# A change to a kernel

A Trainium2 kernel in raw Bass. Each change is traced through the code before it is run; then its result is given, and at the end why.

## The inputs

From the reference program:

~~~python
D_MODEL = 1024
BATCH = 1
SEQ = 512
DEPTH = 1
N_META = 16
CHUNK = 128
PAD_FRONT = CHUNK - N_META
D_MIX = D_MODEL
RET_HEADS = 4
RET_DK = D_MIX // 2 // RET_HEADS
RET_DV = D_MIX // 2 // RET_HEADS
MLSTM_HEADS = 4
MLSTM_DH = D_MIX // 2 // MLSTM_HEADS
CONV_K = 5
N_EXPERTS = 16
EC_CAPACITY = 2
D_FF = 128 * ((8 * D_MODEL // 3 + 127) // 128)
ROPE_BASE = 10000.0
EPS = 1e-6
NEG = -1e30
RET_QK = RET_HEADS * RET_DK
RET_V = RET_HEADS * RET_DV
ML_W = MLSTM_HEADS * MLSTM_DH
N_GATES = 4 * MLSTM_HEADS
PROJ_SIZES = (RET_QK, RET_QK, RET_V, RET_V, ML_W, ML_W, ML_W, ML_W, N_GATES)
PROJ_COLS = sum(PROJ_SIZES)
SPLIT_AT = tuple(int(s) for s in np.cumsum(PROJ_SIZES)[:-1])
N_MEM = 256
SSD_D_INNER = D_MODEL
SSD_HEAD_DIM = 64
SSD_HEADS = SSD_D_INNER // SSD_HEAD_DIM
SSD_GROUPS = 4
SSD_HEADS_PER_GROUP = SSD_HEADS // SSD_GROUPS
SSD_STATE = 128
SSD_CONV = 4
SSD_CHUNK = 128
SSD_CONV_DIM = SSD_D_INNER + 2 * SSD_GROUPS * SSD_STATE
DIL_HEADS_PER_GROUP = 4
def setup_inputs(seed=0):
    out = dict(first_inputs(seed))
    for name, value in second_inputs(seed + 1).items():
        if name != "x":
            out[name + "_2"] = value
    return out
def setup_inputs(seed=0):
    import zlib
    import numpy as np
    out = dict(_drawn_inputs(seed))
    spreads = {}
    factors = {'conv_b': 3.337,
     'dil_q_norm_w_2': 6.268,
     'dil_k_norm_w_2': 6.015,
     'mem_norm_w_2': 5.351,
     'mem_q_norm_w_2': 7.268,
     'mem_k_norm_w_2': 5.875,
     'ssd_conv_b_2': 8.0,
     'ssd_d_2': 8.0,
     'ssd_norm_w_2': 5.457,
     'norm_ffn_w_2': 3.942}
    for name, (base, spread) in spreads.items():
        noise = np.random.default_rng([zlib.crc32(name.encode()), seed]).standard_normal(out[name].shape)
        drawn = base * np.exp(spread * noise) if base else spread * noise
        out[name] = jnp.asarray(drawn.astype(out[name].dtype))
    for name, factor in factors.items():
        out[name] = (out[name] * factor).astype(out[name].dtype)
    return out
~~~

## The kernel

This version passes the check below. Parts that the changes do not touch are left out, as marked.

~~~python
from contextlib import ExitStack, contextmanager
import concourse.bass as bass
from concourse import mybir
ALU = mybir.AluOpType
ACT = mybir.ActivationFunctionType
F32 = mybir.dt.float32
I32 = mybir.dt.int32
U32 = mybir.dt.uint32
F32R = mybir.dt.float32r
AX_X = mybir.AxisListType.X
P = 128
D = 1024
KD = D // P
SEQ = 512
META = 16
TOK = SEQ + META
# ... lines 17 to 19 left out
NT = SEQ // P
# ... lines 21 to 49 left out
    def ps(self, name, shape, dt=F32):
        return self.stack.enter_context(self.nc.psum_tensor(f"{self.name}_{name}", shape, dt))
# ... lines 52 to 55 left out
    before = nc.snapshot_sems()
# ... lines 57 to 79 left out
def normalise(nc, name, x, tiles, gain_col, ident, xT, gain_row=None, kept=None):
    n_tiles = len(tiles)
    split = isinstance(xT, tuple)
    with Stage(nc, name) as st:
# ... lines 84 to 98 left out
        def part(buf, n):
# ... lines 100 to 104 left out
        with nc.Block() as block:
            @block.scalar
            def _(act):
# ... lines 108 to 115 left out
                for n in range(n_tiles if split else 0):
# ... lines 117 to 120 left out
                    act.copy(part(xT[0], n), to_split(n)).then_inc(high_done, 1)
            @block.vector
            def _(dve):
# ... lines 124 to 126 left out
                order(dve.tensor_scalar(ssq[:, :], ssq[:, :], 1.0 / D, EPS, ALU.mult, ALU.add))
# ... lines 128 to 139 left out
                def evacuate(n):
# ... lines 141 to 143 left out
                    if split:
# ... lines 145 to 147 left out
                        dve.tensor_tensor(part(xT[1], n), to_split(n), part(xT[0], n).bitcast(F32),
                                          ALU.subtract).then_inc(evac_done, 1)
                    elif kept is None:
                        dve.tensor_tensor(part(xT, n), turned_of(n), gain, ALU.mult).then_inc(evac_done, 1)
                    else:
                        dve.tensor_copy(part(xT, n), turned_of(n)).then_inc(evac_done, 1)
# ... lines 154 to 174 left out
        self.col, self.rows, self.parts, self.tokens, self.after = col, rows, parts, tokens, after
# ... lines 176 to 179 left out
def added_chunks(w, source, x, tiles):
    return [(w[:, :, n * 256:(n + 1) * 256], source, token_jobs(
        tiles, 256, lambda nc, i, r, ps, n=n: nc.vector.tensor_tensor(
            x[:r, i, n * 256:(n + 1) * 256], x[:r, i, n * 256:(n + 1) * 256], ps, ALU.add), "dve"))
# ... lines 184 to 277 left out
    def __init__(self, nc, st, name, chunks, banks=3, wide=256, k_max=KD):
        self.nc, self.chunks, self.banks = nc, chunks, banks
        self.jobs = [(c, job) for c, (_, _, js) in enumerate(chunks) for job in js]
        self.first, self.last = {}, {}
# ... lines 282 to 429 left out
def split_of(st, name, shape, side="left"):
# ... lines 431 to 445 left out
def head_norm(dve, order, act_sem, dve_sem, y, tiles, stats, moments, inv):
# ... lines 447 to 451 left out
    order(dve.tensor_scalar(inv[:, :], moments[:, :, 1], EPS, None, ALU.add))
# ... lines 453 to 460 left out
def retention(nc, io, rqk, rv, rg, y):
    scale = float(P) ** -0.5
    n_t = len(ALL_TILES)
    with Stage(nc, "ret") as st:
# ... lines 465 to 481 left out
        mixed = st.ps("mixed", [P, 4, 512])
        landed, rot_half, rotated, abs_done, soft_done, arg_done = (
            st.sem(s) for s in ("landed", "rot_half", "rotated", "abs_done", "soft_done", "arg_done"))
        exp_done, decay_ready, scored, weighted_ready, mix_done, mix_out = (
            st.sem(s) for s in ("exp_done", "decay_ready", "scored", "weighted_ready", "mix_done", "mix_out"))
        var_ready, root_ready, dve_order, act_order = (
            st.sem(s) for s in ("var_ready", "root_ready", "dve_order", "act_order"))
        with nc.Block() as block:
# ... lines 490 to 498 left out
            def _(act):
# ... lines 500 to 508 left out
                for h in range(HEADS):
                    act.wait_ge(arg_done, h + 1)
                    act.activation(arg[:, :], arg[:, :], ACT.Exp).then_inc(exp_done, 1)
                    for n, (i, rows, _) in enumerate(ALL_TILES):
                        m = h * n_t + n
                        act.wait_ge(mix_done, m + 1)
                        act.copy(y[:rows, i, h * P:(h + 1) * P], mixed[:rows, m % 4, 0:P]).then_inc(mix_out, 1)
# ... lines 516 to 518 left out
            def _(dve):
# ... lines 520 to 522 left out
                for g in range(2):
# ... lines 524 to 528 left out
                    dve.tensor_tensor(x, x, swapped[:, :, :], ALU.add).then_inc(rotated, 1)
# ... lines 530 to 533 left out
                for h in range(HEADS):
                    order(dve.tensor_scalar(arg[:, :], ahead[:, :], lg[:, h:h + 1], None, ALU.mult))
                    dve.scalar_tensor_tensor(arg[:, :], behind[:, :], lg[:, HEADS + h:HEADS + h + 1], arg[:, :],
                                             ALU.mult, ALU.add).then_inc(arg_done, 1)
# ... lines 538 to 542 left out
                    for n, (_, rows, col) in enumerate(ALL_TILES):
                        m = h * n_t + n
                        dve.wait_ge(scored, m + 1)
                        if h >= 2:
                            dve.wait_ge(mix_done, n_t * (h - 1))
# ... lines 548 to 553 left out
                dve.wait_ge(mix_out, n_t * HEADS)
# ... lines 555 to 559 left out
            def _(pe):
                pe.wait_ge(rotated, 2)
                for h in range(HEADS):
# ... lines 563 to 572 left out
                    for n, (_, rows, col) in enumerate(ALL_TILES):
                        m = h * n_t + n
                        if m >= 4:
                            pe.wait_ge(mix_out, m - 3)
                        for s, (si, srows, _) in enumerate(ALL_TILES):
                            last = pe.matmul(mixed[:rows, m % 4, 0:P], weighted[:srows, h % 2, s, col:col + rows],
                                             rv[:srows, si, h * P:(h + 1) * P],
                                             start=(s == 0), stop=(s == n_t - 1))
                        last.then_inc(mix_done, 1)
def mlstm_gates(nc, io, cols, gates, ident, g_col, exp_col, max_rows, scratch):
    with Stage(nc, "mlg") as st:
# ... lines 584 to 594 left out
        with nc.Block() as block:
            @block.vector
            def _(dve):
                order = InOrder(dve, dve_order)
                order(dve.memset(ones[:, :], 1.0))
                for g in range(4):
                    order(dve.tensor_scalar(gates[:, g, :], gates[:, g, :], cols[:HEADS, first + g:first + g + 1],
                                            None, ALU.add))
# ... lines 603 to 607 left out
                for d in range(2):
                    def way(ap):
                        return ap if d == 0 else ap[:, ::-1]
                    order(dve.tensor_tensor_scan(way(run[:, d, :]), ones[:, :], way(lf[:, d, :]), 0.0,
                                                 ALU.mult, ALU.add))
# ... lines 613 to 615 left out
                    order(dve.tensor_tensor(rows4[:, 2 + d, :], run[:, d, :], top[:, d, :], ALU.add))
# ... lines 617 to 648 left out
def conv_silu(nc, name, padded, n_tiles, taps, tokens, weight, bias, out):
    with Stage(nc, name) as st:
        acc = st.sb("acc", [P, 2, tokens])
        conv_done, silu_done, dve_order = st.sem("conv_done"), st.sem("silu_done"), st.sem("dve_order")
        with nc.Block() as block:
            @block.vector
            def _(dve):
                order = InOrder(dve, dve_order)
                for c in range(n_tiles):
# ... lines 658 to 660 left out
                    order(dve.tensor_scalar(a, padded[:, c, 0:tokens], weight(c, 0), bias(c), ALU.mult, ALU.add))
                    for j in range(1, taps):
                        ins = dve.scalar_tensor_tensor(a, padded[:, c, j:j + tokens], weight(c, j), a,
                                                       ALU.mult, ALU.add)
# ... lines 665 to 682 left out
def mlstm(nc, io, qk, v1, mo, y, g_col, exp_col, max_rows):
# ... lines 684 to 687 left out
    with Stage(nc, "mls") as st:
        raw = st.sb("raw", [P, n_t, TOK])
        arg = st.sb("arg", [P, 3, TOK])
        weight = st.sb("weight", [P, 2, n_t, TOK])
# ... lines 692 to 698 left out
        mixed = st.ps("mixed", [P, 4, 512])
        landed, scored, raw_ready, arg_ready, exp_ready, weight_ready, mix_done, mix_out = (
            st.sem(s) for s in ("landed", "scored", "raw_ready", "arg_ready", "exp_ready", "weight_ready",
                                "mix_done", "mix_out"))
# ... lines 703 to 706 left out
        with nc.Block() as block:
# ... lines 708 to 733 left out
            def _(dve):
# ... lines 735 to 747 left out
                def weigh(p, n):
# ... lines 749 to 753 left out
                    if p >= 2:
                        dve.wait_ge(mix_done, n_t * (p - 1))
                    if n == 0:
                        dve.wait_ge(raw_ready, n_t * (h + 1))
                    order(dve.tensor_tensor(weight[:rows, p % 2, n, lo:hi], arg[:rows, m % 3, lo:hi],
                                            raw[:rows, n, lo:hi], ALU.mult))
                    dve.tensor_tensor(weight[:rows, p % 2, n, col:col + rows],
                                      weight[:rows, p % 2, n, col:col + rows], keep[:rows, d, 0:rows],
                                      ALU.mult).then_inc(weight_ready, 1)
                def take_out(p):
                    h, d = passes[p]
                    for n, (i, rows, _) in enumerate(order_of):
                        m = p * n_t + n
                        dve.wait_ge(mix_done, m + 1)
                        ps = mixed[:rows, m % 4, :]
# ... lines 769 to 776 left out
                        else:
                            ins = dve.scalar_tensor_tensor(out, ps[:, 0:P], c, out, ALU.mult, ALU.add)
                        ins.then_inc(mix_out, 1)
                        dve.wait_ge(mix_out, m + 1)
# ... lines 781 to 796 left out
            def _(pe):
# ... lines 798 to 807 left out
                def mix(p):
                    h, d = passes[p]
                    pe.wait_ge(weight_ready, n_t * (p + 1))
                    for n, (_, rows, col) in enumerate(order_of):
                        m = p * n_t + n
                        if m >= 4:
                            pe.wait_ge(mix_out, m - 3)
                        keys = range(0, n + 1) if d == 0 else range(n, n_t)
                        for s in keys:
                            si, srows, _ = order_of[s]
                            last = pe.matmul(mixed[:rows, m % 4, 0:P + 1],
                                             weight[:srows, p % 2, s, col:col + rows], v1[:srows, si, h, :],
                                             start=(s == keys[0]), stop=(s == keys[-1]))
                        last.then_inc(mix_done, 1)
# ... lines 822 to 827 left out
def turn_rows(nc, name, x, tiles, ident, xT, k_tiles=KD):
    split = isinstance(xT, tuple)
    with Stage(nc, name) as st:
# ... lines 831 to 834 left out
        def part(buf, n):
            _, rows, col = tiles[n]
            return buf[:, :, col:col + rows]
        with nc.Block() as block:
# ... lines 839 to 848 left out
            def _(act):
                for n in range(len(tiles) if split else 0):
                    act.wait_ge(turn_done, n + 1)
                    act.copy(part(xT[0], n), turned_of(n)).then_inc(high_done, 1)
            @block.vector
            def _(dve):
                for n in range(len(tiles)):
                    if split:
                        dve.wait_ge(high_done, n + 1)
                        dve.tensor_tensor(part(xT[1], n), turned_of(n), part(xT[0], n).bitcast(F32),
                                          ALU.subtract).then_inc(taken, 1)
                    else:
                        dve.wait_ge(turn_done, n + 1)
                        dve.tensor_copy(part(xT, n), turned_of(n)).then_inc(taken, 1)
def route(nc, io, h, h_dram, u, u_dram, uT, ident, slot_gate, slot_tok):
    n_t = len(ALL_TILES)
    with Stage(nc, "route") as st:
# ... lines 866 to 879 left out
        with nc.Block() as block:
# ... lines 881 to 909 left out
            def _(dve):
# ... lines 911 to 920 left out
                order(dve.tensor_reduce(total[:, :], logits[:, :, :], AX_X, ALU.add))
# ... lines 922 to 950 left out
def expert_ffn(nc, io, u_dram, slot_gate, slot_tok, ident, h_dram):
# ... lines 952 to 970 left out
    with Stage(nc, "ffn") as st:
# ... lines 972 to 1018 left out
        with nc.Block() as block:
# ... lines 1020 to 1032 left out
            def _(pool):
# ... lines 1034 to 1041 left out
                def store(e):
# ... lines 1043 to 1046 left out
                    pool.indirect_dma_start(h_dram, bass.IndirectOffsetOnAxis(ap=y_rows[:, 0:1], axis=0),
                                            result[:, :], None, compute_op=ALU.add).then_inc(y_added, 16)
# ... lines 1049 to 1299 left out
SSD_HEADS = 16
SSD_HD = D // SSD_HEADS
SSD_GROUPS = 4
SSD_RATIO = SSD_HEADS // SSD_GROUPS
# ... lines 1304 to 1317 left out
OFF_DQ = OFF_DT + SSD_HEADS
# ... lines 1319 to 1331 left out
def rms_groups(nc, name, xs, groups, width, gain, feed=None):
    n = len(xs)
    with Stage(nc, name) as st:
# ... lines 1335 to 1340 left out
        with nc.Block() as block:
# ... lines 1342 to 1354 left out
            def _(dve):
                order = InOrder(dve, dve_order)
                for i in range(n):
                    dve.wait_ge(squared, i + 1)
                    dve.tensor_reduce(ssq[:, i, :], grouped(squares[:, i % 2, :]), AX_X, ALU.add
                                      ).then_inc(summed, 1)
                dve.wait_ge(summed, n)
                order(dve.tensor_scalar(ssq[:, :, :], ssq[:, :, :], 1.0 / width, EPS, ALU.mult, ALU.add))
# ... lines 1363 to 1383 left out
def ssd_prepare(nc, io, cols, dt_raw, xbc, ident, acum_col, xs, x_dt, scratch, x_stored, feed):
    with Stage(nc, "ssp") as st:
        dt = st.sb("dt", [SSD_HEADS, SEQ])
        soft = st.sb("soft", [SSD_HEADS, SEQ])
        acum = st.sb("acum", [SSD_HEADS, SEQ])
        ones = st.sb("ones", [SSD_HEADS, SEQ])
        a = st.sb("a", [SSD_HEADS, 1])
        dt_col = st.sb("dt_col", [P, NT, SSD_HEADS])
        small = st.ps("small", [P, NT, 2, SSD_HEADS])
        turned = st.ps("turned", [P, 2, D])
        abs_done, soft_done, a_done, rows_done, cols_turned, x_turned, x_out, stored, dve_order, act_order = (
            st.sem(s) for s in ("abs_done", "soft_done", "a_done", "rows_done", "cols_turned", "x_turned", "x_out",
                                "stored", "dve_order", "act_order"))
        bias, a_log = COLS_2["dt_bias"][0], COLS_2["a_log"][0]
        with nc.Block() as block:
            @block.vector
            def _(dve):
                order = InOrder(dve, dve_order)
                order(dve.memset(ones[:, :], 1.0))
                order(dve.tensor_scalar(dt_raw[:, :], dt_raw[:, :], cols[:SSD_HEADS, bias:bias + 1], None, ALU.add))
                dve.scalar_tensor_tensor(soft[:, :], dt_raw[:, :], -1.0, dt_raw[:, :], ALU.mult,
                                         ALU.max).then_inc(abs_done, 1)
                dve.wait_ge(soft_done, 1)
                order(dve.scalar_tensor_tensor(dt[:, :], dt_raw[:, :], 0.0, soft[:, :], ALU.max, ALU.add))
                dve.wait_ge(a_done, 1)
                order(dve.tensor_scalar(soft[:, :], dt[:, :], a[:, :], -1.0, ALU.mult, ALU.mult))
                dve.tensor_tensor_scan(acum[:, :], ones[:, :], soft[:, :], 0.0, ALU.mult, ALU.add
                                       ).then_inc(rows_done, 1)
                dve.wait_ge(cols_turned, 1)
                order(dve.tensor_copy(acum_col[:, :, :], small[:, :, 0, :]))
                order(dve.tensor_copy(dt_col[:, :, :], small[:, :, 1, :]))
                dve.wait_ge(x_stored, 16)
                for i in range(NT):
                    dve.wait_ge(x_turned, i + 1)
                    order(dve.tensor_copy(xs[:, i, :], turned[:, i % 2, :]))
                    dve.sem_inc(x_out, 1)
                    order(dve.tensor_tensor(
                        x_dt[:, i, :].rearrange("p (h e) -> p h e", h=SSD_HEADS),
                        xs[:, i, :].rearrange("p (h e) -> p h e", h=SSD_HEADS),
                        dt_col[:, i, :].unsqueeze(2).broadcast_to([P, SSD_HEADS, SSD_HD]), ALU.mult))
                    feed.dve(dve, i, NT)
            @block.scalar
            def _(act):
                order = InOrder(act, act_order)
                act.activation(a[:, :], cols[:SSD_HEADS, a_log:a_log + 1], ACT.Exp).then_inc(a_done, 1)
                act.wait_ge(abs_done, 1)
                order(act.activation(soft[:, :], soft[:, :], ACT.Exp, scale=-1.0))
                act.activation(soft[:, :], soft[:, :], ACT.Ln, bias=1.0).then_inc(soft_done, 1)
                feed.act(act)
            @block.gpsimd
            def _(pool):
                feed.pool(pool)
            @block.tensor
            def _(pe):
                def turn_x(i):
                    if i >= 2:
                        pe.wait_ge(x_out, i - 1)
                    for k in range(KD):
                        last = pe.transpose(turned[:, i % 2, k * P:(k + 1) * P], xbc[:, k, i * P:(i + 1) * P],
                                            ident[:, :])
                    last.then_inc(x_turned, 1)
                turn_x(0)
                turn_x(1)
                feed.pe(pe, 0, 4)
                feed.pe(pe, 1, 4)
                pe.wait_ge(rows_done, 1)
                for i in range(NT):
                    pe.transpose(small[:, i, 0, :], acum[:, i * P:(i + 1) * P], ident[:SSD_HEADS, :SSD_HEADS])
                    last = pe.transpose(small[:, i, 1, :], dt[:, i * P:(i + 1) * P], ident[:SSD_HEADS, :SSD_HEADS])
                last.then_inc(cols_turned, 1)
                feed.pe(pe, 2, 4)
                turn_x(2)
                feed.pe(pe, 3, 4)
                turn_x(3)
            @block.sync
            def _(sp):
                feed.sp(sp, 0, 2)
                sp.wait_ge(rows_done, 1)
                sp.dma_start(scratch, acum[:, :]).then_inc(stored, 16)
                feed.sp(sp, 1, 2)
                sp.wait_ge(stored, 16)
def ssd(nc, io, xbc, acum_dram, acum_col, x_dt, z, y, feed, z_end):
    ring = 2 * SSD_RATIO
    with Stage(nc, "ssd") as st:
        raw = st.sb("raw", [P, NT, SEQ])
        arg = st.sb("arg", [P, 3, SEQ])
        weight = st.sb("weight", [P, 2, NT, SEQ])
# ... lines 1471 to 1477 stand in the diff
        rows_in = [st.sem("rows_in0"), st.sem("rows_in1")]
        with nc.Block() as block:
            @block.sync
            def _(sp):
                def rows_of(group):
                    if group >= 2:
                        sp.wait_ge(arg_ready, NT * SSD_RATIO * (group - 1))
                    for hd in range(group * SSD_RATIO, (group + 1) * SSD_RATIO):
                        sp.dma_start(xbc[:, hd % ring, :], acum_dram[hd:hd + 1, :].partition_broadcast(P)
                                     ).then_inc(rows_in[group % 2], 16)
                rows_of(0)
                sp.dma_start(keep[:, :, :], io["c_keep"]).then_inc(landed, 16)
                sp.dma_start(skip[:, :], io["ssd_d_row"].partition_broadcast(P)).then_inc(landed, 16)
                rows_of(1)
                for p in range(SSD_HEADS):
                    feed.sp(sp, p, SSD_HEADS)
                    if p in (SSD_RATIO, 2 * SSD_RATIO):
                        rows_of(p // SSD_RATIO + 1)
                sp.wait_ge(landed, 32)
            @block.gpsimd
            def _(pool):
                feed.pool(pool)
            @block.scalar
            def _(act):
                for p in range(SSD_HEADS):
                    g = p // SSD_RATIO
                    if p % SSD_RATIO == 0:
                        if p:
                            act.wait_ge(weight_ready, NT * p)
                        for n in range(NT):
                            act.wait_ge(scored, g * NT + n + 1)
                            act.copy(raw[:, n, n * P:], scores[:, (g * NT + n) % 2, n * P:]).then_inc(raw_ready, 1)
                    for n in range(NT):
                        m = p * NT + n
                        act.wait_ge(arg_ready, m + 1)
                        act.activation(arg[:, m % 3, n * P:], arg[:, m % 3, n * P:], ACT.Exp
                                       ).then_inc(exp_ready, 1)
                    feed.act(act, p, SSD_HEADS)
            @block.vector
            def _(dve):
                order = InOrder(dve, dve_order)
                dve.wait_ge(landed, 32)
                def exponents(p, n):
                    m = p * NT + n
                    if m >= 3:
                        dve.wait_ge(weight_ready, m - 2)
                    if n == 0 and p % SSD_RATIO == 0:
                        group = p // SSD_RATIO
                        dve.wait_ge(rows_in[group % 2], 16 * SSD_RATIO * (group // 2 + 1))
                    dve.tensor_scalar(arg[:, m % 3, n * P:], xbc[:, p % ring, n * P:], acum_col[:, n, p:p + 1], 0.0,
                                      ALU.subtract, ALU.min).then_inc(arg_ready, 1)
                def weigh(p, n):
                    m = p * NT + n
                    dve.wait_ge(exp_ready, m + 1)
                    if p >= 2:
                        dve.wait_ge(mix_done, NT * (p - 1))
                    dve.tensor_tensor(weight[:, p % 2, n, n * P:], arg[:, m % 3, n * P:], raw[:, n, n * P:],
# ... lines 1535 to 1545 stand in the diff
                    if p % SSD_RATIO == 0:
                        dve.wait_ge(raw_ready, NT * (p // SSD_RATIO + 1))
                        for n in range(NT):
                            order(dve.tensor_tensor(raw[:, n, n * P:(n + 1) * P], raw[:, n, n * P:(n + 1) * P],
                                                    keep[:, 0, :], ALU.mult))
                    for n in range(NT):
                        if n + 2 < NT:
                            exponents(p, n + 2)
                        weigh(p, n)
                    if p:
# ... lines 1556 to 1562 stand in the diff
            @block.tensor
            def _(pe):
                def score(g):
                    for n in range(NT):
                        m = g * NT + n
                        if m >= 2:
                            pe.wait_ge(raw_ready, m - 1)
                        pe.matmul(scores[:, m % 2, n * P:], xbc[:, KD + g, n * P:(n + 1) * P],
                                  xbc[:, KD + SSD_GROUPS + g, n * P:SEQ], start=True, stop=True
# ... lines 1572 to 1583 stand in the diff
                for p in range(SSD_HEADS):
                    feed.pe(pe, p, SSD_HEADS)
                    if p % SSD_RATIO == SSD_RATIO - 1 and p + 1 < SSD_HEADS:
                        score(p // SSD_RATIO + 1)
                    mix(p)
def rope(nc, io, qk):
    heads = 2 * DIL_HEADS
    two_pi = (6.28125, 0.00193500518798828125, 3.0199159819567e-07)
    magic = 1.5 * 2.0 ** 23
    pi = 3.1415925
    with Stage(nc, "rope") as st:
        pos_i = st.sb("pos_i", [P, NT], I32)
        pos = st.sb("pos", [P, NT])
        inv = st.sb("inv", [P, ROT_HALF])
        ang = st.sb("ang", [P, NT, ROT_HALF])
        turns = st.sb("turns", [P, 2, NT, ROT_HALF])
        rest = st.sb("rest", [P, 2, NT, ROT_HALF])
        a, b, c, d = (st.sb(s, [P, heads, ROT_HALF]) for s in "abcd")
        landed, reduced, sines, dve_order = (st.sem(s) for s in ("landed", "reduced", "sines", "dve_order"))
        with nc.Block() as block:
            @block.sync
            def _(sp):
                sp.dma_start(pos_i[:, :], io["positions"]).then_inc(landed, 16)
                sp.dma_start(inv[:, :], io["c_inv"].partition_broadcast(P)).then_inc(landed, 16)
                sp.wait_ge(landed, 32)
            @block.vector
            def _(dve):
                order = InOrder(dve, dve_order)
                dve.wait_ge(landed, 32)
                order(dve.tensor_copy(pos[:, :], pos_i[:, :]))
                order(dve.tensor_tensor(ang[:, :, :], pos[:, :].unsqueeze(2).broadcast_to([P, NT, ROT_HALF]),
                                        inv[:, :].unsqueeze(1).broadcast_to([P, NT, ROT_HALF]), ALU.mult))
                for w in range(2):
                    t, r = turns[:, w, :, :], rest[:, w, :, :]
                    order(dve.tensor_scalar(t, ang[:, :, :], 0.15915494309189535, 0.25 * w, ALU.mult, ALU.add))
                    order(dve.tensor_scalar(t, t, magic, None, ALU.add))
                    order(dve.tensor_scalar(t, t, magic, None, ALU.subtract))
                    order(dve.scalar_tensor_tensor(r, t, -two_pi[0], ang[:, :, :], ALU.mult, ALU.add))
                    order(dve.scalar_tensor_tensor(r, t, -two_pi[1], r, ALU.mult, ALU.add))
                    order(dve.scalar_tensor_tensor(r, t, -two_pi[2], r, ALU.mult, ALU.add))
                    if w:
                        order(dve.tensor_scalar(r, r, 1.5707963267948966, None, ALU.add))
                    order(dve.tensor_scalar(r, r, pi, -pi, ALU.min, ALU.max))
                dve.sem_inc(reduced, 1)
                dve.wait_ge(sines, 1)
                for i in range(NT):
                    x1, x2 = qk[:, i, :, 0:ROT_HALF], qk[:, i, :, ROT_HALF:ROT]
                    sin = rest[:, 0, i, :].unsqueeze(1).broadcast_to([P, heads, ROT_HALF])
                    cos = rest[:, 1, i, :].unsqueeze(1).broadcast_to([P, heads, ROT_HALF])
                    order(dve.tensor_tensor(a[:, :, :], x1, cos, ALU.mult))
                    order(dve.tensor_tensor(b[:, :, :], x2, sin, ALU.mult))
                    order(dve.tensor_tensor(c[:, :, :], x2, cos, ALU.mult))
                    order(dve.tensor_tensor(d[:, :, :], x1, sin, ALU.mult))
                    order(dve.tensor_tensor(x1, a[:, :, :], b[:, :, :], ALU.subtract))
                    order(dve.tensor_tensor(x2, c[:, :, :], d[:, :, :], ALU.add))
            @block.scalar
            def _(act):
                act.wait_ge(reduced, 1)
                act.activation(rest[:, :, :, :], rest[:, :, :, :], ACT.Sin).then_inc(sines, 1)
def attend(nc, name, units, ident, groups, wide, scale):
    n_u = len(units)
    with Stage(nc, name) as st:
        s = st.sb("s", [P, 2, groups, wide])
        pT = st.sb("pT", [P, 2, groups, wide])
        peak = st.sb("peak", [P, 2])
        total = st.sb("total", [P, 2])
        scores = st.ps("scores", [P, groups, 512])
        turned = st.ps("turned", [P, groups, 512])
        mixed = st.ps("mixed", [P, 2, 512])
        scored, masked, peaked, exped, turn_done, turn_out, mix_done, mix_out, dve_order = (
            st.sem(x) for x in ("scored", "masked", "peaked", "exped", "turn_done", "turn_out", "mix_done",
                                "mix_out", "dve_order"))
        with nc.Block() as block:
            @block.tensor
            def _(pe):
                def score(u):
                    pieces, w, _, _, _ = units[u]
                    if u:
                        pe.wait_ge(masked, u)
                    for g in range(groups):
# ... lines 1664 to 1676 left out
                def mix(u):
                    _, w, _, values, out = units[u]
                    pe.wait_ge(turn_out, u + 1)
                    if u >= 2:
                        pe.wait_ge(mix_out, u - 1)
                    blocks = [(g, n) for g in range(groups) for n in range(w // P)]
                    for g, n in blocks:
                        last = pe.matmul(mixed[:, u % 2, 0:out.shape[1]], pT[:, u % 2, g, n * P:(n + 1) * P],
                                         values(g, n), start=((g, n) == blocks[0]), stop=((g, n) == blocks[-1]))
                    last.then_inc(mix_done, 1)
# ... lines 1687 to 1694 left out
            def _(dve):
                order = InOrder(dve, dve_order)
                for u in range(n_u + 2):
                    if u < n_u:
# ... lines 1699 to 1705 left out
                        else:
                            order(dve.scalar_tensor_tensor(now, scores[:, :, 0:w], scale, mask, ALU.mult, ALU.add))
# ... lines 1708 to 1711 left out
                    if u >= 2:
                        v, out = u - 2, units[u - 2][4]
                        dve.wait_ge(mix_done, v + 1)
                        order(dve.reciprocal(total[:, v % 2:v % 2 + 1], total[:, v % 2:v % 2 + 1]))
                        order(dve.tensor_scalar(out, mixed[:, v % 2, 0:out.shape[1]], total[:, v % 2:v % 2 + 1],
                                                None, ALU.mult))
                        dve.sem_inc(mix_out, 1)
            @block.scalar
            def _(act):
                for u in range(n_u + 1):
                    if u < n_u:
                        w = units[u][1]
                        act.wait_ge(peaked, u + 1)
                        if u >= 2:
                            act.wait_ge(mix_out, u - 1)
# ... lines 1727 to 1729 left out
                    if u >= 1:
                        v, w = u - 1, units[u - 1][1]
                        act.wait_ge(turn_done, v + 1)
                        if v >= 2:
                            act.wait_ge(mix_done, v - 1)
# ... lines 1735 to 1775 left out
G_TOK = 4
G_GROUPS = DTOK // G_TOK
G_BATCH = 16
# ... lines 1779 to 1794 left out
    last = SEL_PIECES - 1
# ... lines 1796 to 1799 left out
    before = {"dot": ("finish", 0), "coef": ("dot", PEER_SLOTS - 1), "acc": ("coef", 0)}
# ... lines 1801 to 1836 left out
class Selection:
    def __init__(self, nc, io, st, sc, cand):
# ... lines 1839 to 1846 left out
        self.part = st.sb("part", [P, 2, H, T], U32)
# ... lines 1848 to 1876 left out
    def piece(self, i, n, turned):
        H, T, order, dve = PEER_HEADS, PEER_TOP, self.order, self.dve
        part, partf, picked, top, cand = self.part, self.partf, self.picked, self.top, self.cand
# ... lines 1880 to 1886 left out
        elif n == 10:
            order(dve.tensor_copy(self.ixf[:, :, :], self.ix[:, :, :]))
            v4 = self.v[:, :, :].rearrange("p (h c) t -> p h c t", c=2)
            order(dve.tensor_tensor(cand[:, :, :, :], v4[:, :, 0, :].unsqueeze(3).broadcast_to([P, H, T, T]),
                                    v4[:, :, 1, :].unsqueeze(2).broadcast_to([P, H, T, T]), ALU.add))
# ... lines 1892 to 1894 left out
        elif n == 16:
            order(dve.tensor_scalar(part[:, 0, :, :], self.pos[:, :, :], 4, None, ALU.logical_shift_right))
            order(dve.tensor_scalar(part[:, 1, :, :], self.pos[:, :, :], T - 1, None, ALU.bitwise_and))
            order(dve.tensor_copy(partf[:, :, :, :], part[:, :, :, :]))
# ... lines 1899 to 1902 left out
        elif n < 23:
# ... lines 1904 to 1914 left out
            else:
                order(dve.tensor_reduce(picked[:, c, :, :], match, AX_X, ALU.add))
        else:
            if i == 0:
                for a, b in ((0, 1), (1, 0)):
                    order(dve.scalar_tensor_tensor(
                        self.row_f[:, a, :].rearrange("p (h t) -> p h t", h=H), picked[:, a, :, :], float(PEER_KEYS),
                        picked[:, b, :, :], ALU.mult, ALU.add))
# ... lines 1923 to 1927 left out
    def finish(self, i, turned):
# ... lines 1929 to 1934 left out
        order(dve.tensor_reduce(self.total[:, :], t, AX_X, ALU.add))
# ... lines 1936 to 1939 left out
def peer_experts(nc, io, hn, hnT, h, ident, score_dram, a_dram, g_dram, h_dram, out):
# ... lines 1941 to 1947 left out
    with Stage(nc, "peer") as st:
# ... lines 1949 to 1960 left out
        ps = st.ps("ps", [P, 8, 512])
# ... lines 1962 to 1990 left out
        with nc.Block() as block:
# ... lines 1992 to 2087 left out
            def _(pe):
# ... lines 2089 to 2130 left out
                for b in range(PAIRS):
# ... lines 2132 to 2136 left out
                    for t in range(DENSE):
                        for j in range(2):
                            for part, c in ((c_high, 0), (c_low, 1)):
                                lhs = part[:, b % 2, j, t * P:(t + 1) * P]
# ... lines 2141 to 2151 left out
            def _(act):
                act.wait_ge(select.iota_in, 16)
                for q in range(PEER_BLOCKS + 2):
# ... lines 2155 to 2170 left out
                    for task in (plan[q - 1] if 1 <= q <= PEER_BLOCKS else ()):
# ... lines 2172 to 2180 left out
                        elif task[0] == "g":
                            n = group_no[task]
                            batch, part = divmod(n, G_BATCH // G_TOK)
# ... lines 2184 to 2186 left out
                            act.copy(staged[:, batch % 2, :, part * G_TOK:(part + 1) * G_TOK],
# ... lines 2188 to 2222 left out
            def _(dve):
                accumulated = 0
                for q in range(PEER_BLOCKS):
# ... lines 2226 to 2235 left out
                    for task in plan[q]:
# ... lines 2237 to 2262 left out
                        elif kind == "acc":
# ... lines 2264 to 2266 left out
                            dve.scalar_tensor_tensor(h[:, DENSE, :], rows[n % ROW_RING], coef[:, task[1]:task[1] + 1],
                                                     h[:, DENSE, :], ALU.mult, ALU.add).then_inc(row_used, 1)
                dve.wait_ge(h_back, 16)
                for t in range(DENSE):
                    dve.wait_ge(tile_summed, t + 1)
                    dve.tensor_tensor(h[:, t, :].rearrange("p (a b) -> p a b", a=2),
                                      h[:, t, :].rearrange("p (a b) -> p a b", a=2),
                                      ps[:, 2 * t:2 * t + 2, :], ALU.add).then_inc(added, 1)
def second_block(nc, io, x, ident, out, dbg=None):
# ... lines 2276 to 2280 left out
    acum_dram = nc.dram_tensor("scratch_acum", [SSD_HEADS, SEQ], F32).ap()
# ... lines 2282 to 2286 left out
    with Stage(nc, "b2") as st:
# ... lines 2288 to 2292 left out
        with Stage(nc, "branches") as br:
# ... lines 2294 to 2297 left out
            with own_semaphores(nc), Stage(nc, "ssdbuf") as s1:
# ... lines 2299 to 2301 left out
                dt_raw = s1.sb("dt_raw", [SSD_HEADS, SEQ])
                acum_col = s1.sb("acum_col", [P, NT, SSD_HEADS])
# ... lines 2304 to 2306 left out
                def convolved(t):
                    def emit(nc, ps):
# ... lines 2309 to 2312 left out
                        for back in range(SSD_CONV):
                            j = SSD_CONV - 1 - back
                            tap = cols[:, w0 + t * SSD_CONV + j:w0 + t * SSD_CONV + j + 1]
                            if back == 0:
                                ins = nc.vector.tensor_scalar(a, ps, tap, cols[:, b0 + t:b0 + t + 1],
                                                              ALU.mult, ALU.add)
                            else:
                                nc.vector.wait_ge(conv_done, done + back - t)
                                ins = nc.vector.scalar_tensor_tensor(a[:, back:SEQ], ps[:, 0:SEQ - back], tap,
                                                                     a[:, back:SEQ], ALU.mult, ALU.add)
# ... lines 2323 to 2337 left out
                chunks.append((w_cols(OFF_DT, SSD_HEADS), uT, [
                    Job("channel", 0, SSD_HEADS, lambda nc, ps: nc.vector.tensor_copy(dt_raw[:, :], ps), "dve")]))
# ... lines 2340 to 2440 left out
            with own_semaphores(nc), Stage(nc, "mergebuf") as s1:
# ... lines 2442 to 2446 left out
                def gated_product(nc, i, ps, cols, first):
# ... lines 2448 to 2452 left out
                    return nc.vector.tensor_tensor(merged[:, i, cols], merged[:, i, cols], gate[:, i, :], ALU.add)
# ... lines 2454 to 2532 left out
def layouts(inputs):
# ... lines 2534 to 2539 left out
    heads[:SSD_HEADS, 0] = inputs["ssd_dt_bias_2"][0]
    heads[:SSD_HEADS, 1] = inputs["ssd_a_log_2"][0]
# ... lines 2542 to 2575 left out
~~~

## The check

Each version is built for the chip and then run in the instruction-level simulator with its race detector on. The run must end, and the outputs must be finite and agree with the reference within bounds. A version can fail by a data race, a semaphore race, a deadlock, NaN or inf, wrong values, a read of memory that it has not written, or a refusal by the build. The simulator fills memory that was never written with NaN and refuses most reads of bytes that still belong to an earlier tile.

## Change 1, to the kernel above

~~~diff
--- before.py
+++ after.py
@@ -1471,7 +1471,7 @@
         keep = st.sb("keep", [P, 2, P])
         skip = st.sb("skip", [P, SSD_HEADS])
         scores = st.ps("scores", [P, 2, 512])
-        mixed = st.ps("mixed", [P, 3, 512])
+        mixed = st.ps("mixed", [P, 2, 512])
         landed, scored, raw_ready, arg_ready, exp_ready, weight_ready, mix_done, mix_out, dve_order = (
             st.sem(s) for s in ("landed", "scored", "raw_ready", "arg_ready", "exp_ready", "weight_ready",
                                 "mix_done", "mix_out", "dve_order"))
@@ -1535,11 +1535,10 @@
                                       ALU.mult).then_inc(weight_ready, 1)
                 def take_out(p):
                     part = slice(p * SSD_HD, (p + 1) * SSD_HD)
-                    for i in range(NT):
-                        m = p * NT + i
-                        dve.wait_ge(mix_done, m + 1)
-                        dve.scalar_tensor_tensor(y[:, i, part], y[:, i, part], skip[:, p:p + 1],
-                                                 mixed[:, m % 3, 0:SSD_HD], ALU.mult, ALU.add).then_inc(mix_out, 1)
+                    dve.wait_ge(mix_done, NT * (p + 1))
+                    dve.scalar_tensor_tensor(y[:, :, part], y[:, :, part], skip[:, p:p + 1],
+                                             mixed[:, p % 2, 0:NT * SSD_HD].rearrange("p (i e) -> p i e", i=NT),
+                                             ALU.mult, ALU.add).then_inc(mix_out, 1)
                 for p in range(SSD_HEADS):
                     exponents(p, 0)
                     exponents(p, 1)
@@ -1556,7 +1555,7 @@
                         take_out(p - 1)
                     feed.dve(dve, p, SSD_HEADS)
                 take_out(SSD_HEADS - 1)
-                dve.wait_ge(mix_out, NT * SSD_HEADS)
+                dve.wait_ge(mix_out, SSD_HEADS)
                 feed.wait_for(dve, z_end - 1)
                 for i in range(NT):
                     order(dve.tensor_tensor(y[:, i, :], y[:, i, :], z[:, i, :], ALU.mult))
@@ -1572,12 +1571,11 @@
                                   ).then_inc(scored, 1)
                 def mix(p):
                     pe.wait_ge(weight_ready, NT * (p + 1))
+                    if p >= 2:
+                        pe.wait_ge(mix_out, p - 1)
                     for i in range(NT):
-                        m = p * NT + i
-                        if m >= 3:
-                            pe.wait_ge(mix_out, m - 2)
                         for n in range(i + 1):
-                            last = pe.matmul(mixed[:, m % 3, 0:SSD_HD], weight[:, p % 2, n, i * P:(i + 1) * P],
+                            last = pe.matmul(mixed[:, p % 2, i * SSD_HD:(i + 1) * SSD_HD], weight[:, p % 2, n, i * P:(i + 1) * P],
                                              x_dt[:, n, p * SSD_HD:(p + 1) * SSD_HD], start=(n == 0), stop=(n == i))
                         last.then_inc(mix_done, 1)
                 score(0)
~~~

### Trace

1. The hunks in order.
   - Hunk 1: `mixed` goes from `[P, 3, 512]` to `[P, 2, 512]` fp32, three PSUM banks to two.
   - Hunk 2: `take_out(p)` replaces four waits, four `scalar_tensor_tensor` and four `mix_out` increments with one wait `mix_done >= NT*(p+1)`, one instruction over `y[:, :, part]` and `mixed[:, p % 2, 0:256]`, and one increment.
   - Hunk 3: the wait before the final product goes from `NT * SSD_HEADS` = 64 to 16.
   - Hunk 4: `mix(p)` loses the per-tile wait `mix_out >= m - 2` and gains `mix_out >= p - 1` for p >= 2. Its output moves to bank `p % 2`, columns `i*64:(i+1)*64`.

2. Space. One slot of 512 fp32 is 2048 bytes, exactly one bank, so slot 0 and slot 1 are separate banks. `scores` holds two more. The stage needs one bank fewer than before. Each matmul writes 64 columns at offset 0, 64, 128 or 192; the last ends at 256 of 512, inside one bank.

3. Four accumulation groups now share one bank on all four quadrants. Does a later `start=True` damage an earlier group? By the Trainium skill's PSUM page, `first_mm` clears the written bits over the whole bank times the quadrants written, but not the data. For p = 0:
   - i=0: one matmul (n=0, start and stop), columns 0:64.
   - i=1: n=0 start clears the bank's bits and overwrites columns 64:128; n=1 finds those bits set and adds.
   - i=2: n=0 start, then n=1 and n=2 add in columns 128:192.
   - i=3: n=0 start, then n=1, 2, 3 add in columns 192:256.

   The loop nest `for i ... for n in range(i + 1)` closes each group before the next opens. No matmul returns to an earlier group's columns, so cleared bits there have no effect and the sums stay readable. Interleaving would have lost partial sums; this nest does not interleave.

4. Stale data on bank reuse. For p = 2, i = 0, n = 0 the start flag overwrites columns 0:64, and likewise every i has its own start. Nothing of head 0 is added to.

5. Can PE overwrite a bank that VectorE still reads? `take_out(q)` raises `mix_out` to q+1 on completion. `mix(p)` waits for p-1, reached when `take_out(p-2)` is complete, and that is the previous user of bank `p % 2`.
   - p=0, 1: no wait, banks 0 and 1 fresh.
   - p=2: waits 1, head 0 taken.
   - p=9: waits 8, head 7 taken, same bank 1.
   - p=15: waits 14, head 13 taken, same bank 1.

   While VectorE reads bank (p-1)%2, PE can be in `mix(p)`, in the other bank. It cannot reach `mix(p+1)`, which needs `mix_out >= p`. No collision on a bank.

6. Can VectorE read a bank that PE is still writing? `mix_done` is still incremented once per i, so after head p it is 4(p+1). `take_out(0)` waits 4, `take_out(7)` waits 32, `take_out(15)` waits 64. The increment is attached to the last matmul of a group, and the TensorE page states that matmuls start and complete in program order, so count 4(p+1) covers all ten matmuls of the head. All 256 columns read were written.

7. Other users of the changed semaphores. `weigh(p)` waits `mix_done >= NT*(p-1)`: at p=2 it is 4, `mix(0)` finished reading `weight[:, 0]`; at p=15 it is 56, head 13 finished. `mix_done` keeps its unit, so this holds. `mix_out` is read by `mix` and by the final wait only in the printed stage. Sixteen calls of `take_out` (p-1 for p=1..15, then 15) give 16, equal to the new constant. Only VectorE raises it and only PE raises `mix_done`, so no wait can be met by a different producer.

8. Waits removed from PE. The old `m - 2` wait protected only the three-slot ring. Did it also protect `weight` or `x_dt`? `weight_ready >= NT*(p+1)` stays at the head of `mix(p)`; `x_dt` is not written in this stage's printed lines. `scores` is guarded by `raw_ready` in `score`. Nothing else leaned on it.

9. Deadlock question. VectorE in trip p runs `weigh(p)`, then `take_out(p-1)`, then the feed.
   - p=0: `weigh(0)` has no `mix_done` wait, reaching `weight_ready` 4; PE runs `mix(0)`.
   - p=1: `weigh(1)`, then `take_out(0)` on `mix_done` 4; PE runs `mix(1)` on `weight_ready` 8 alone.
   - p=2: `weigh(2)` waits `mix_done` 4, met; `take_out(1)` waits 8, coming from `mix(1)`; PE's `mix(2)` waits `mix_out` 1, raised in trip 1.
   - p=15: `mix(15)` waits `mix_out` 14, raised in trip 14; the trailing `take_out(15)` waits 64 from `mix(15)`.

   The old `mix(p)` at i=3 needed `mix_out >= 4p+1`, part of `take_out(p)` itself. The new wait is weaker and is met earlier, so the position of `feed.pe` and `feed.dve` gains no new cycle. The feed's body is left out, but its calls keep their places.

10. The widened instruction. The output and in0 are `y[:, :, part]`, partition plus [4 tiles][64]. in1 is `mixed[:, p % 2, 0:256]`, a [P, 256] view rearranged with i=4 to [P, 4, 64]; element (i, e) is column i*64+e, exactly where `mix` put tile i. The scalar `skip[:, p:p+1]` is [P, 1]. One tensor input is in PSUM, the limit for VectorE, and the output goes to SBUF. Steps remain inside the partition. in0 and the output are the same addresses element for element, an in-place pattern as in `attend` and `conv_silu`. Both SBUF operands start at partition 0.

11. Does `y[:, :, part]` have exactly four tiles? The allocation of `y` is in left-out lines. The printed code walks `y[:, i, :]` and `z[:, i, :]` over `range(NT)`, and this block has only SEQ = 512 tokens, so NT = 4 is the consistent shape. A fifth tile would give a shape mismatch; no printed line suggests one.

12. VectorE read after write. Different heads take disjoint 64-column parts of `y`, so successive `take_out` calls do not overlap. The final product reads all of `y` after `mix_out >= 16`, which includes completion of head 15. `skip` is covered by `landed >= 32` at the top.

13. Weighing. The riskiest access is the four-group bank read in one instruction. It is closed by `dve.wait_ge(mix_done, NT * (p + 1))` together with the sequential loops, and reuse is closed by `pe.wait_ge(mix_out, p - 1)`. The remaining doubt is the unseen shape of `y`. The version is expected to pass.

Verdict before the run: it passes the check (chance of passing: 95 in 100).

### Result

The version passed the check. It also gave the right result on a Trainium2 chip.

## Why change 1 passed

A near version failed with a data race:

~~~text
PsumBankConflict: PSUM bank conflict (core 0): DVE READ(ssd_mixed) and the earlier PE WRITE(ssd_mixed) both use PSUM bank 5, partitions 0-31, and nothing orders them: the earlier instruction is PE instruction #10849 and engine DVE is only synchronized with PE instructions through #10844.
Prior Instruction I-9605 :  PE Matmult out=[dt.float32@ssd_mixed_set+256:[[1024, 128], [1, 64]]] in=[dt.float32@ssdbuf2_x_dt_set+2048:[[4096, 128], [1, 64]], dt.float32@ssd_weight_set+1280:[[4096, 128], [1, 128]]] start_tensor_calc=False stop_tensor_calc=True tile_size=(128, 128) tile_position=(0, 0)  update:S[ssd_mix_done]++1
[cut]
~~~

From that version to this one (the hunks that bear on the fault; one other is left out):

~~~diff
--- before.py
+++ after.py
@@ -1472,5 +1472,5 @@
         skip = st.sb("skip", [P, SSD_HEADS])
         scores = st.ps("scores", [P, 2, 512])
-        mixed = st.ps("mixed", [P, 2, 2, 256])
+        mixed = st.ps("mixed", [P, 2, 512])
         landed, scored, raw_ready, arg_ready, exp_ready, weight_ready, mix_done, mix_out, dve_order = (
             st.sem(s) for s in ("landed", "scored", "raw_ready", "arg_ready", "exp_ready", "weight_ready",
@@ -1536,9 +1536,8 @@
                 def take_out(p):
                     part = slice(p * SSD_HD, (p + 1) * SSD_HD)
-                    for i in range(NT):
-                        m = p * NT + i
-                        dve.wait_ge(mix_done, m + 1)
-                        dve.scalar_tensor_tensor(y[:, i, part], y[:, i, part], skip[:, p:p + 1],
-                                                 mixed[:, m % 2, m // 2 % 2, 0:SSD_HD], ALU.mult, ALU.add).then_inc(mix_out, 1)
+                    dve.wait_ge(mix_done, NT * (p + 1))
+                    dve.scalar_tensor_tensor(y[:, :, part], y[:, :, part], skip[:, p:p + 1],
+                                             mixed[:, p % 2, 0:NT * SSD_HD].rearrange("p (i e) -> p i e", i=NT),
+                                             ALU.mult, ALU.add).then_inc(mix_out, 1)
                 for p in range(SSD_HEADS):
                     exponents(p, 0)
@@ -1573,10 +1572,9 @@
                 def mix(p):
                     pe.wait_ge(weight_ready, NT * (p + 1))
+                    if p >= 2:
+                        pe.wait_ge(mix_out, p - 1)
                     for i in range(NT):
-                        m = p * NT + i
-                        if m >= 4:
-                            pe.wait_ge(mix_out, m - 3)
                         for n in range(i + 1):
-                            last = pe.matmul(mixed[:, m % 2, m // 2 % 2, 0:SSD_HD], weight[:, p % 2, n, i * P:(i + 1) * P],
+                            last = pe.matmul(mixed[:, p % 2, i * SSD_HD:(i + 1) * SSD_HD], weight[:, p % 2, n, i * P:(i + 1) * P],
                                              x_dt[:, n, p * SSD_HD:(p + 1) * SSD_HD], start=(n == 0), stop=(n == i))
                         last.then_inc(mix_done, 1)
~~~

The place most easily broken is a PSUM bank that PE fills while VectorE still reads it. Slots of 512 fp32 are whole banks, and head p uses bank `p % 2`. `pe.wait_ge(mix_out, p - 1)` releases a bank only after `take_out(p - 2)`, and `dve.wait_ge(mix_done, NT * (p + 1))` keeps VectorE out until the head's ten matmuls are complete.

The near version had two banks of two 256-column halves. Its tile m waited for `mix_out` m - 3 from m = 4 on, and tiles 0 to 3 had no `mix_out` wait. So tile m could start while VectorE read tile m - 2 in the other half of the same bank.

The message fits m = 2, p = 0. Output +256 is `m % 2 = 0`, `m // 2 % 2 = 1`. Weight +1280 is n = 2, i = 2, and x_dt +2048 is n = 2, p = 0. The five instructions #10845 to #10849 match the two matmuls of tile 1 and the three of tile 2, so the read was likely tile 0's, ordered only by `mix_done` 1.

The deciding rule, a PE write and a VectorE read may not overlap in one bank and quadrant even at disjoint columns, comes from the message and the Trainium skill's PSUM page. Sharing a bank among four groups is sound because each closes before the next `start`.

The trace in hindsight. The forecast was right. Step 5 decided it, with step 6 for the other direction and step 3 for the groups in one bank. Recounted: head 15 waits for `mix_out` 14, which is head 13 taken; `mix_done` reaches 64; `mix_out` reaches 16; a head has 1 + 2 + 3 + 4 = 10 matmuls; the old wait at i = 3 was 4p + 1. Step 11 rested on the left-out allocation of `y`, and step 9 on the left-out body of the feed. The pass settles both for the build and the simulator, and the right result on the chip agrees.

To carry over. When a PSUM ring is repacked so that several tiles share a bank, check that the writer's wait frees the whole bank rather than the columns, and that accumulation groups in that bank run one after another.
